# A change to a kernel

A Trainium2 kernel in Tile for eight cores. Each change is traced through the code before it is run; then its result is given, and at the end why.

## The inputs

From the reference program:

~~~python
D_MODEL = 2048
BATCH = 1
SEQ = 256
DEPTH = 1
HEAD_DIM = 128
LRU_BLOCKS = 6
LRU_BD = 128
LRU_W = LRU_BLOCKS * LRU_BD
LRU_C = 8.0
CONV_W = 4
SWA_HEADS = 6
SWA_W = SWA_HEADS * HEAD_DIM
DILATED_PATTERNS = ((128, 1), (512, 4), (2048, 16))
SB_HEADS = 4
SB_W = SB_HEADS * HEAD_DIM
MIX_W = LRU_W + SWA_W + SB_W
IN_W = 2 * LRU_W + 3 * SWA_W + 3 * SB_W
Q_BLOCK = 128
REL_BUCKETS = 32
REL_MAX_DIST = 2048
PEER_HEADS = 8
PEER_NKEYS = 128
PEER_EXPERTS = PEER_NKEYS * PEER_NKEYS
PEER_DQ = 256
PEER_TOPK = 16
TOK_BLOCK = 128
NEG_INF = -1e30
EPS = 1e-6
kernel_name = "hybrid_lru_dilated_stickbreak_peer_block"
_drawn_inputs = setup_float32
def setup_float32(seed: int = 0) -> dict:
    key = jax.random.key(0)
    ks = jax.random.split(key, 24)
    D = D_MODEL
    f32 = jnp.float32
    def nrm(k, shape, s):
        return jax.random.normal(k, shape, f32) * s
    u = jax.random.uniform(ks[13], (DEPTH, LRU_W), f32, minval=0.9, maxval=0.999)
    sig = u ** (1.0 / LRU_C)
    lam = jnp.log(sig) - jnp.log1p(-sig)
    return {
        "x": nrm(ks[0], (BATCH, SEQ, D), 1.0),
        "c": nrm(ks[1], (BATCH, D), 1.0),
        "w_mod": nrm(ks[2], (DEPTH, D, 6 * D), 0.5 * D ** -0.5),
        "b_mod": nrm(ks[3], (DEPTH, 6 * D), 0.02),
        "norm_mix": 1.0 + nrm(ks[4], (DEPTH, D), 0.02),
        "norm_ffn": 1.0 + nrm(ks[5], (DEPTH, D), 0.02),
        "w_in": nrm(ks[6], (DEPTH, D, IN_W), D ** -0.5),
        "conv_w": nrm(ks[7], (DEPTH, CONV_W, LRU_W), CONV_W ** -0.5),
        "conv_b": nrm(ks[8], (DEPTH, LRU_W), 0.02),
        "lru_w_rec": nrm(ks[9], (DEPTH, LRU_BLOCKS, LRU_BD, LRU_BD), LRU_BD ** -0.5),
        "lru_b_rec": nrm(ks[10], (DEPTH, LRU_W), 0.02),
        "lru_w_in": nrm(ks[11], (DEPTH, LRU_BLOCKS, LRU_BD, LRU_BD), LRU_BD ** -0.5),
        "lru_b_in": nrm(ks[12], (DEPTH, LRU_W), 0.02),
        "lru_lambda": lam,
        "rel_bias": nrm(ks[14], (REL_BUCKETS, SWA_HEADS), 0.1),
        "gnorm_lru": 1.0 + nrm(ks[15], (DEPTH, LRU_W), 0.02),
        "gnorm_swa": 1.0 + nrm(ks[16], (DEPTH, SWA_W), 0.02),
        "gnorm_sb": 1.0 + nrm(ks[17], (DEPTH, SB_W), 0.02),
        "w_out": nrm(ks[18], (DEPTH, MIX_W, D), MIX_W ** -0.5),
        "peer_wq": nrm(ks[19], (DEPTH, D, PEER_HEADS * PEER_DQ), D ** -0.5),
        "peer_subkeys": nrm(ks[20], (DEPTH, PEER_HEADS, 2, PEER_NKEYS, PEER_DQ // 2), (PEER_DQ // 2) ** -0.5),
        "peer_u": nrm(ks[21], (DEPTH, PEER_EXPERTS, D), D ** -0.5),
        "peer_v": nrm(ks[22], (DEPTH, PEER_EXPERTS, D), 1.0),
        "final_norm": 1.0 + nrm(ks[23], (D,), 0.02),
    }
def setup_float32(seed=0):
    import zlib
    import numpy as np
    out = dict(_drawn_inputs(seed))
    spreads = {}
    factors = {'norm_mix': 3.73,
     'conv_b': 2.819,
     'lru_b_rec': 31.574,
     'lru_b_in': 24.613,
     'rel_bias': 3.337,
     'gnorm_lru': 96.27,
     'gnorm_swa': 99.625,
     'gnorm_sb': 124.255,
     'final_norm': 23.201,
     'norm_ffn': 18.718}
    for name, (base, spread) in spreads.items():
        noise = np.random.default_rng([zlib.crc32(name.encode()), seed]).standard_normal(out[name].shape)
        drawn = base * np.exp(spread * noise) if base else spread * noise
        out[name] = jnp.asarray(drawn.astype(out[name].dtype))
    for name, factor in factors.items():
        out[name] = (out[name] * factor).astype(out[name].dtype)
    return out
def setup_inputs():
    return {k: jnp.asarray(v).astype(jnp.bfloat16) for k, v in setup_float32(0).items()}
~~~

## The kernel

This version passes the check below. Parts that the changes do not touch are left out, as marked.

~~~python
import numpy as np
import concourse.bass as bass
from concourse import mybir
from concourse.kernels.custom_comms.mesh import (
    tile_mesh_allgather_device,
    tile_mesh_alltoall_device,
    tile_mesh_reducescatter_device,
)
AF = mybir.ActivationFunctionType
ALU = mybir.AluOpType
BF = mybir.dt.bfloat16
F32 = mybir.dt.float32
U32 = mybir.dt.uint32
AX = mybir.AxisListType.X
GROUPS = [list(range(8))]
EPS = 1e-6
SCALE = 128.0 ** -0.5
def input_shard_spec():
    ax = ("core_a", "core_b", "hbm")
    return {
        "w_out": (None, None, ax),
        "peer_wq": (None, None, ax),
        "peer_subkeys": (None, ax, None, None, None),
        "peer_u": (None, ax, None),
        "peer_v": (None, ax, None),
# ... lines 26 to 32 left out
    mult = (d <= 128).astype(int) + ((d % 4 == 0) & (d <= 512)) + ((d % 16 == 0) & (d <= 2048))
# ... lines 34 to 38 left out
def kernel(tc, ins, outs):
    nc = tc.nc
    V, S, P, T = nc.vector, nc.scalar, nc.gpsimd, nc.tensor
    pid = nc.partition_id()
    isB = pid >= 6
    n6 = nc.s_assert_within(pid - isB * 2, 0, 5)
    p2 = nc.s_assert_within((pid - 6) * isB, 0, 1)
# ... lines 46 to 50 left out
    c_iota = nc.inline_tensor(np.tile(np.arange(128, dtype=np.float32), (128, 1)), name="c_iota")
    c_onehot = nc.inline_tensor(onehot_np, name="c_onehot")
    c_maskrow = nc.inline_tensor(maskrow_np, name="c_maskrow")
    c_sbmask = nc.inline_tensor(sbmask_np, name="c_sbmask")
    from contextlib import ExitStack
    es = ExitStack()
    with es:
        cst = es.enter_context(tc.sbuf_pool(name="cst", bufs=1))
        ps = es.enter_context(tc.psum_pool(name="ps", bufs=1))
        dr = es.enter_context(tc.tile_pool(name="dr", bufs=1, space=bass.MemoryType.DRAM))
        def bank(name="mm", bufs=6):
            return ps.tile([128, 512], F32, name="mm", tag="mm", bufs=bufs)
        def tbank():
            return ps.tile([128, 1024], BF, name="tp", tag="tp", bufs=2)
        ident = cst.tile([128, 128], F32, name="ident")
        identb = cst.tile([128, 128], BF, name="identb")
        iota = cst.tile([128, 128], F32, name="iota")
        iotab = cst.tile([128, 128], BF, name="iotab")
        ones = cst.tile([128, 128], F32, name="ones")
        onesb = cst.tile([128, 1], BF, name="onesb")
        mhalf = cst.tile([128, 8], F32, name="mhalf")
        zeros = cst.tile([128, 256], F32, name="zeros")
        par0 = cst.tile([32, 128], BF, name="par0")
        par = cst.tile([32, 128], BF, name="par")
        pv = cst.tile([128, 64], F32, name="pv")
        V.memset(par[:], 0.0)
        V.memset(ones[:], 1.0)
# ... lines 78 to 89 stand in the diff
            return ap.rearrange("(r p) -> r p", p=128)
        D = nc.sync.dma_start
# ... lines 92 to 104 stand in the diff
        G_(out=par[27:29, :], in_=ins["gnorm_sb"][0, bass.ds(p2 * 256, 256)].rearrange("(r p) -> r p", p=128))
        G_(out=par[12:14, :], in_=ins["norm_ffn"][0, bass.ds(pid * 256, 256)].rearrange("(r p) -> r p", p=128))
# ... lines 107 to 129 stand in the diff
                    d.ins, flight[-depth].ins.name,
                    mybir.DependencyInfo(mybir.DependencyClass.Sync, mybir.DependencyReason.DATA),
                    reason="pace",
                )
            flight.append(d)
            return d
# ... lines 136 to 150 stand in the diff
                bulk(wzs[i][:, kk:kk + 4, :, :], win[:, kk:kk + 4, bass.ds(offB[i], 256)].rearrange("p k (a c) -> p k a c", a=2),
                     cond=isB, cond_hint=False)
# ... lines 153 to 176 stand in the diff
        cth = cst.tile([128, 16], F32, name="cth")
        cs2 = cst.tile([128, 16, 2], BF, name="cs2")
        S.activation(cth[:], col(0, 16), AF.Tanh, scale=0.5)
        V.scalar_tensor_tensor(csf[:], cth[:], 1.0, col(0, 16), ALU.add, ALU.mult)
        V.tensor_scalar(csf[:], csf[:], 0.5, None, ALU.mult)
        V.tensor_copy(cs2[:, :, 0], csf[:])
        V.tensor_tensor(cs2[:, :, 1], csf[:], cs2[:, :, 0], ALU.subtract)
        def mod_piece(w, ns, base, dst):
            mp = bank()
            for s in range(ns):
                for j in range(2):
                    o = (s * 2 + j) * 2
                    for k in range(16):
                        T.matmul(mp[:, o:o + 2], w[s][:, k, j * 128:(j + 1) * 128], cs2[:, k, :],
                                 start=(k == 0), stop=(k == 15))
            t = cst.tile([128, ns * 2], F32, name=f"modt{base}")
# ... lines 193 to 206 stand in the diff
            V.tensor_scalar(t[:], ss, 1.0 / nd, EPS, ALU.mult, ALU.add)
# ... lines 208 to 217 stand in the diff
        for tb in range(2):
# ... lines 219 to 225 stand in the diff
                k = k2 * 2 + kk
                for tb in range(2):
                    o = b[:, kk * 256 + tb * 128:kk * 256 + (tb + 1) * 128]
                    T.matmul(o, xt[:, tb, k * 128:(k + 1) * 128], dg[:, tb, 0, :], start=True, stop=False)
# ... lines 230 to 236 stand in the diff
            hf = early.tile([128, 256], F32, name="hf", tag="hf", bufs=4)
            S.activation(hf[:], xnTs[k // 8][:, k % 8, :], AF.Identity, scale=Af[:, k:k + 1], bias=Bf[:, k:k + 1])
# ... lines 239 to 268 stand in the diff
        V.tensor_scalar(sp[:, 2:3], sp[:, 0:1], 4.0, None, ALU.mult)
# ... lines 270 to 276 stand in the diff
            tpb = tbank()
            for s2 in range(blocks):
                T.transpose(tpb[:, s2 * 128:(s2 + 1) * 128], prob[:, s2 * 128:(s2 + 1) * 128], identb[:])
            pT = early.tile([128, 256], BF, name="pT", tag="pT", bufs=3)
            V.tensor_copy(pT[:, 0:blocks * 128], tpb[:, 0:blocks * 128])
            for s2 in range(blocks):
                T.matmul(dst_ps, vN[:, vsel, s2, :], pT[:, s2 * 128:(s2 + 1) * 128],
                         start=(s2 == 0), stop=(s2 == blocks - 1))
# ... lines 285 to 305 stand in the diff
            xcb = early.tile([128, 256], BF, name="xcb")
            V.tensor_copy(xcb[:], xc)
# ... lines 308 to 313 stand in the diff
            S.activation(a_, thr, AF.Exp, scale=sp[:, 1:2], bias=sp[:, 1:2])
            V.scalar_tensor_tensor(gx, thi, 1.0, xc, ALU.add, ALU.mult)
# ... lines 316 to 336 stand in the diff
                V.reduce_max(st[:, 0:1], L[:, 0:n], AX)
                V.tensor_scalar(st[:, 1:2], st[:, 0:1], -1.0, None, ALU.mult)
                S.activation(L[:, 0:n], L[:, 0:n], AF.Exp, bias=st[:, 1:2], accum_out=st[:, 2:3])
                V.reciprocal(st[:, 3:4], st[:, 2:3])
                Pn = early.tile([128, 256], BF, name=f"Pn{tb}")
                V.tensor_scalar(Pn[:, 0:n], L[:, 0:n], st[:, 3:4], None, ALU.mult)
                pv_mm(Pn, 0, ybp[:, tb * 128:(tb + 1) * 128], tb + 1)
            S.activation(ysq[:, 2:4, :].rearrange("p a b -> p (a b)"), ybp[:, 0:256], AF.Square)
            V.tensor_scalar(yab[:, 1, :], ybp[:, 0:256], col(53), None, ALU.mult)
        with role.Else():
            zq, zk, zv = bank(), bank(), bank()
            for i in range(2):
                zT(wt(i), zq[:, i * 256:(i + 1) * 256])
            for i in range(2):
# ... lines 351 to 357 stand in the diff
            S.copy(vN[:].rearrange("p a b c -> p (a b c)"), zv[:])
            for i in range(2):
                ycp = bank()
                for tb in range(2):
                    n = (tb + 1) * 128
                    lc = bank()
                    T.matmul(lc[:, 0:n], qc[:, i * 256 + tb * 128:i * 256 + (tb + 1) * 128], kc[:, i * 256:i * 256 + n], start=True, stop=True)
                    om, cp = fA[2 * (2 * i + tb)], fA[2 * (2 * i + tb) + 1]
                    S.activation(om[:, 0:n], lc[:, 0:n], AF.Tanh, scale=0.5 * SCALE)
                    V.tensor_scalar(om[:, 0:n], om[:, 0:n], -0.5, 0.5, ALU.mult, ALU.add)
                    V.tensor_tensor(om[:, 0:n], om[:, 0:n], sbm[:, tb, 0:n], ALU.max)
                    V.memset(cp[:, n:n + 1], 1.0)
                    V.tensor_tensor_scan(cp[:, 0:n][:, ::-1], om[:, 0:n][:, ::-1], zeros[:, 0:n], 1.0, ALU.mult, ALU.add)
                    Ab = early.tile([128, 256], BF, name="Ab", tag="Ab", bufs=2)
                    V.tensor_tensor(Ab[:, 0:n], cp[:, 1:n + 1], cp[:, 0:n], ALU.subtract)
                    pv_mm(Ab, i, ycp[:, tb * 128:(tb + 1) * 128], tb + 1)
                S.activation(ysq[:, 2 * i:2 * i + 2, :].rearrange("p a b -> p (a b)"), ycp[:, 0:256], AF.Square)
                V.tensor_scalar(yab[:, i, :], ycp[:, 0:256], col(59 + i), None, ALU.mult)
# ... lines 376 to 390 stand in the diff
            b = bank()
            for j in range(2):
                d = cst.tile([128, 128], F32, name="dgt", tag="dgt", bufs=2)
                V.tensor_scalar(d[:], ident[:], c2[:, j:j + 1], None, ALU.mult)
                T.matmul(b[:, j * 128:(j + 1) * 128], ones[:], d[:], start=True, stop=True)
            r = cst.tile([128, 256], F32, name=name)
            S.copy(r[:], b[:, 0:256])
            return r
        g1b = row_bcast(mine2[:, 0:2], "g1b")
# ... lines 400 to 408 stand in the diff
            V.reduce_sum(gs[:, 1, tb:tb + 1], yssall[:, 0:6, 2 + tb], AX)
            V.reduce_sum(gs[:, 2, tb:tb + 1], yssall[:, 6:8, :].rearrange("p r (a t) -> p t r a", t=2)[:, tb], mybir.AxisListType.XY)
        V.tensor_scalar(gs[:, 2, :], gs[:, 2, :], 768.0 / 512.0, None, ALU.mult)
        gr = rstd_of(gs[:].rearrange("p a b -> p (a b)"), 6, 768, "gr")
        x1 = cst.tile([128, 2, 256], F32, name="x1")
        x1s = cst.tile([128, 2], F32, name="x1s")
        ob_c = bank()
        for tb in range(2):
            ob = bank()
            for r in range(6):
                T.matmul(ob[:, 0:256], yaball[:, r, 0, tb * 128:(tb + 1) * 128], wo[:, r, :], start=(r == 0), stop=(r == 5))
            for r in range(6):
                T.matmul(ob[:, 256:512], yaball[:, r, 1, tb * 128:(tb + 1) * 128], wo[:, 6 + r, :], start=(r == 0), stop=(r == 5))
            for h in range(4):
                T.matmul(ob_c[:, tb * 256:(tb + 1) * 256], yaball[:, 6 + h // 2, h % 2, tb * 128:(tb + 1) * 128], wo[:, 12 + h, :], start=(h == 0), stop=(h == 3))
            mx = late0.tile([128, 256], F32, name="mx", tag="mx", bufs=2)
            V.tensor_scalar(mx[:], ob[:, 0:256], gr[:, tb:tb + 1], None, ALU.mult)
            V.scalar_tensor_tensor(mx[:], ob[:, 256:512], gr[:, 2 + tb:3 + tb], mx[:], ALU.mult, ALU.add)
            V.scalar_tensor_tensor(mx[:], ob_c[:, tb * 256:(tb + 1) * 256], gr[:, 4 + tb:5 + tb], mx[:], ALU.mult, ALU.add)
            V.tensor_tensor(mx[:], mx[:], g1b[:], ALU.mult)
            V.tensor_tensor(x1[:, tb, :], mx[:], xs[:, tb, :], ALU.add)
            S.activation(mx[:], x1[:, tb, :], AF.Square, accum_out=x1s[:, tb:tb + 1])
        x1sall = cst.tile([128, 8, 2], F32, name="x1sall")
        tile_mesh_allgather_device(tc, x1sall[:], x1s[:], "R p f -> S p R f", replica_groups=GROUPS)
        x1t = cst.tile([128, 2], F32, name="x1t")
        V.reduce_sum(x1t[:], x1sall[:].rearrange("p r f -> p f r"), AX)
        x1r = rstd_of(x1t[:], 2, 2048, "x1r")
        h2 = late0.tile([128, 2, 256], BF, name="h2")
        h2T = late0.tile([128, 2, 256], BF, name="h2T")
        for tb in range(2):
# ... lines 439 to 481 stand in the diff
                act_ps[0] = bank()
            ap_ = act_ps[0]
            for k in range(16):
                T.matmul(ap_[:, (e % 2) * 256:(e % 2 + 1) * 256], uTs[e // 2][:, e % 2, k, :], h2k[:, k, :], start=(k == 0), stop=(k == 15))
            if e % 2:
                S.activation(actg[:, e - 1:e + 1, :].rearrange("p a b -> p (a b)"), ap_[:], AF.Gelu_apprx_tanh)
        rt = es.enter_context(tc.sbuf_pool(name="rt", bufs=1))
        skT = rt.tile([128, 2, 128], F32, name="skT")
        tps = tbank()
        for cc in range(2):
            T.transpose(tps[:, cc * 128:(cc + 1) * 128], sk[:, cc, :], identb[:])
        V.tensor_copy(skT[:].rearrange("p a b -> p (a b)"), tps[:, 0:256])
        qp = bank()
        for cc in range(2):
            for k in range(16):
                T.matmul(qp[:, cc * 256:(cc + 1) * 256], wq[:, k, cc * 128:(cc + 1) * 128], h2k[:, k, :], start=(k == 0), stop=(k == 15))
        qT = rt.tile([128, 2, 256], F32, name="qT")
        V.tensor_copy(qT[:].rearrange("p a b -> p (a b)"), qp[:])
        scp = bank()
        for tb in range(2):
            for cc in range(2):
                i = tb * 2 + cc
# ... lines 504 to 513 stand in the diff
        for i in range(4):
            s2 = rt.tile([128, 128], F32, name="s2", tag="s2", bufs=2)
            V.max(v16[:, i, 0:8], sc[:, i, :])
            V.match_replace(s2[:], v16[:, i, 0:8], sc[:, i, :], -1e30)
# ... lines 518 to 521 left out
        cand = rt.tile([128, 2, 256], F32, name="cand")
        best = rt.tile([128, 2, 16], F32, name="best")
        pos = rt.tile([128, 2, 16], U32, name="pos")
        for tb in range(2):
            V.tensor_tensor(cand[:, tb, :].rearrange("p (a b) -> p a b", b=16),
                            v16[:, 2 * tb, :].unsqueeze(2).to_broadcast([128, 16, 16]),
                            v16[:, 2 * tb + 1, :].unsqueeze(1).to_broadcast([128, 16, 16]), ALU.add)
            c2 = rt.tile([128, 256], F32, name="c2", tag="c2", bufs=2)
# ... lines 530 to 534 left out
        ab = rt.tile([128, 2, 2, 16], U32, name="ab")
        abf = rt.tile([128, 2, 2, 16], F32, name="abf")
# ... lines 537 to 539 left out
        nb = rt.tile([128, 2, 2], F32, name="nb")
        lst = rt.tile([128, 3, 2, 16], BF, name="lst")
        ge = rt.tile([128, 2, 16], F32, name="ge")
        V.tensor_scalar(nb[:, 0, :], best[:, :, 0], -1.0, None, ALU.mult)
        for tb in range(2):
            S.activation(ge[:, tb, :], best[:, tb, :], AF.Exp, bias=nb[:, 0, tb:tb + 1], accum_out=nb[:, 1, tb:tb + 1])
        rz = rt.tile([128, 2], F32, name="rz")
        V.reciprocal(rz[:], nb[:, 1, :])
        for tb in range(2):
            V.tensor_scalar(lst[:, 2, tb, :], ge[:, tb, :], rz[:, tb:tb + 1], None, ALU.mult)
        for cc in range(2):
            for tb in range(2):
                ohg = rt.tile([128, 16, 16], F32, name="ohg", tag="ohg", bufs=2)
                V.tensor_tensor(ohg[:], abf[:, cc, tb, :].unsqueeze(2).to_broadcast([128, 16, 16]),
                                iota[:, 0:16].unsqueeze(1).to_broadcast([128, 16, 16]), ALU.is_equal)
                V.tensor_tensor(ohg[:], ohg[:], i16f[:, 2 * tb + cc, :].unsqueeze(1).to_broadcast([128, 16, 16]), ALU.mult)
                with nc.allow_low_precision("indices below 128 are exact"):
                    V.reduce_sum(lst[:, cc, tb, :], ohg[:], AX)
        lp = tbank()
# ... lines 559 to 574 stand in the diff
                oh2 = rt.tile([128, 4, 128], BF, name="oh2", tag="oh2", bufs=3)
                gh1 = rt.tile([128, 4, 128], BF, name="gh1", tag="gh1", bufs=3)
            V.tensor_scalar(oh2[:, t % 4, :], iotab[:], lrf[:, 1, t:t + 1], None, ALU.is_equal)
            V.tensor_scalar(gh1[:, t % 4, :], iotab[:], lrf[:, 0, t:t + 1], lrf[:, 2, t:t + 1], ALU.is_equal, ALU.mult)
            T.matmul(gb[:, (t % 4) * 128:(t % 4 + 1) * 128], oh2[:, t % 4, :], gh1[:, t % 4, :], start=True, stop=True)
            if t % 4 == 3:
# ... lines 581 to 629 stand in the diff
~~~

## The check

Each version is built for the chip and then run in the instruction-level simulator with its race detector on. The run must end, and the outputs must be finite and agree with the reference within bounds. A version can fail by a data race, a semaphore race, a deadlock, NaN or inf, wrong values, a read of memory that it has not written, or a refusal by the build. The simulator fills memory that was never written with NaN and refuses most reads of bytes that still belong to an earlier tile. Tile gives a tile its slot at its first write; tiles of one tag take their slots in the order in which the code first writes them, while other ready work may be reordered; a deadlock over slots is found when the kernel is built.

## Change 1, to the kernel above

~~~diff
--- before.py
+++ after.py
@@ -78,12 +78,12 @@
         V.memset(onesb[:], 1.0)
         V.memset(mhalf[:], -0.5)
         V.memset(zeros[:], 0.0)
-        l8p = es.enter_context(tc.sbuf_pool(name="l8p", bufs=5))
-        b8p = es.enter_context(tc.sbuf_pool(name="b8p", bufs=8))
-        def L8(shape, dt=BF):
-            return l8p.tile(shape, dt, name="l8", tag="l8")
-        def B8(shape, dt=BF, tag="b8", bufs=8):
-            return b8p.tile(shape, dt, name=tag, tag=tag, bufs=bufs)
+        l8p = es.enter_context(tc.sbuf_pool(name="l8p", bufs=1))
+        b8p = es.enter_context(tc.sbuf_pool(name="b8p", bufs=1))
+        def SL(slot, shape, dt=BF):
+            return b8p.tile(shape, dt, name=f"s{slot}", tag=f"s{slot}", bufs=1)
+        def LL(slot, shape, dt=BF):
+            return l8p.tile(shape, dt, name=f"l{slot}", tag=f"l{slot}", bufs=1)
         early_cm = tc.sbuf_pool(name="early", bufs=1)
         early = early_cm.__enter__()
         def rows(ap, n):
@@ -92,13 +92,23 @@
         D(out=par0[0:16, :], in_=rows(ins["c"][0], 16))
         D(out=par0[16:32, :], in_=rows(ins["norm_mix"][0], 16))
         D(out=ident[:], in_=c_ident[:, :])
-        xt = L8([128, 2, 2048])
+        xt = LL(0, [128, 2, 2048])
         wmod = ins["w_mod"][0].rearrange("(k p) (s c) -> p k s c", p=128, s=6)
         bmod = ins["b_mod"][0].rearrange("(s c) -> s c", s=6)
         G_ = P.dma_start
-        G_(out=par[0:12, :], in_=bmod[:, bass.ds(pid * 256, 256)].rearrange("s (r p) -> s r p", p=128))
         wrec = cst.tile([128, 128], BF, name="wrec")
         wgin = cst.tile([128, 128], BF, name="wgin")
+        sbm = early.tile([128, 2, 256], F32, name="sbm")
+        relb = cst.tile([32, 1], BF, name="relb")
+        ohb = early.tile([32, 512], BF, name="ohb")
+        mrow = early.tile([1, 512], F32, name="mrow")
+        flip = cst.tile([128, 128], F32, name="flip")
+        sk = cst.tile([128, 2, 128], BF, name="sk")
+        xs = cst.tile([128, 2, 256], BF, name="xs")
+        G_(out=ohb[:], in_=c_onehot[:, :])
+        G_(out=mrow[:], in_=c_maskrow[:, :])
+        G_(out=relb[:], in_=ins["rel_bias"][:, bass.ds(n6, 1)])
+        G_(out=par[0:12, :], in_=bmod[:, bass.ds(pid * 256, 256)].rearrange("s (r p) -> s r p", p=128))
         for i, nm in enumerate(("conv_b", "lru_b_rec", "lru_b_in", "lru_lambda", "gnorm_lru", "gnorm_swa")):
             G_(out=par[16 + i:17 + i, :], in_=ins[nm][0:1, bass.ds(n6 * 128, 128)])
         G_(out=par[23:27, :], in_=ins["conv_w"][0, :, bass.ds(n6 * 128, 128)])
@@ -107,23 +117,9 @@
         G_(out=par[14:16, :], in_=ins["final_norm"][bass.ds(pid * 256, 256)].rearrange("(r p) -> r p", p=128))
         G_(out=wrec[:], in_=ins["lru_w_rec"][0, bass.ds(n6, 1), :, :].rearrange("o j k -> (o j) k"))
         G_(out=wgin[:], in_=ins["lru_w_in"][0, bass.ds(n6, 1), :, :].rearrange("o j k -> (o j) k"))
-        sbm = early.tile([128, 2, 256], F32, name="sbm")
-        relb = cst.tile([32, 1], BF, name="relb")
-        ohb = early.tile([32, 512], BF, name="ohb")
-        mrow = early.tile([1, 512], F32, name="mrow")
-        flip = cst.tile([128, 128], F32, name="flip")
-        sk = cst.tile([128, 2, 128], BF, name="sk")
-        xs = cst.tile([128, 2, 256], BF, name="xs")
-        G_(out=relb[:], in_=ins["rel_bias"][:, bass.ds(n6, 1)])
-        G_(out=ohb[:], in_=c_onehot[:, :])
-        G_(out=mrow[:], in_=c_maskrow[:, :])
         G_(out=flip[:], in_=c_flip[:, :])
-        G_(out=sbm[:], in_=c_sbmask[:, :, :].rearrange("t p s -> p t s"))
-        G_(out=iota[:], in_=c_iota[:, :])
-        G_(out=sk[:], in_=ins["peer_subkeys"][0, 0].rearrange("c k d -> k c d"))
-        G_(out=xs[:], in_=ins["x"][0].rearrange("(t p) d -> p t d", p=128)[:, :, bass.ds(pid * 256, 256)])
         flight = []
-        def bulk(out, in_, depth=3, **kw):
+        def bulk(out, in_, depth=4, **kw):
             d = nc.sync.dma_start(out=out, in_=in_, **kw)
             if len(flight) >= depth:
                 tc.add_manual_dep(
@@ -136,15 +132,15 @@
         for tb in range(2):
             for q in range(2):
                 bulk(xt[:, tb, q * 1024:(q + 1) * 1024], ins["x"][0, tb * 128:(tb + 1) * 128, q * 1024:(q + 1) * 1024])
-        def load_mod(s, **kw):
-            w = B8([128, 16, 256], **kw)
+        def load_mod(s, tl):
+            w = tl([128, 16, 256])
             for kk in range(0, 16, 4):
                 bulk(w[:, kk:kk + 4, :], wmod[:, kk:kk + 4, s, bass.ds(pid * 256, 256)])
             return w
-        wm1 = [load_mod(s, tag="u8", bufs=2) for s in range(2)]
+        wm1 = [load_mod(s, lambda sh, s=s: SL(s, sh)) for s in range(2)]
         win = ins["w_in"][0].rearrange("(k p) c -> p k c", p=128)
-        wzs = [B8([128, 16, 2, 128], tag="n8", bufs=3) for _ in range(3)]
-        offA = [n6 * 128 + 768, n6 * 128, n6 * 128 + 1536, n6 * 128 + 2304, n6 * 128 + 3072]
+        wzs = [SL(6 + i, [128, 16, 2, 128]) for i in range(3)]
+        offA = [n6 * 128, n6 * 128 + 1536, n6 * 128 + 2304, n6 * 128 + 768, n6 * 128 + 3072]
         offB = [p2 * 256 + 3840, p2 * 256 + 4352, p2 * 256 + 4864]
         for i in range(3):
             for kk in range(0, 16, 4):
@@ -153,24 +149,31 @@
         for m in range(5):
             for kk in range(0, 16, 8):
                 bulk(wzs[m // 2][:, kk:kk + 8, m % 2, :], win[:, kk:kk + 8, bass.ds(offA[m], 128)], cond=(pid < 6))
-        wo = L8([128, 16, 256])
+        wo = LL(1, [128, 16, 256])
         wov = ins["w_out"][0].rearrange("(k p) c -> p k c", p=128)
         for kk in range(0, 16, 4):
             bulk(wo[:, kk:kk + 4, :], wov[:, kk:kk + 4, :])
-        wm2 = [load_mod(s) for s in range(2, 5)]
-        wq = L8([128, 16, 256])
+        wm2 = [load_mod(2, lambda sh: SL(12, sh)), load_mod(3, lambda sh: SL(0, sh)), load_mod(4, lambda sh: LL(4, sh))]
+        uv = ins["peer_u"][0].rearrange("(e p) d -> p e d", p=128)
+        vw = ins["peer_v"][0].rearrange("(e p) d -> p e d", p=128)
+        uTs, uns, vvs = {}, {}, {}
+        def load_pair(dst, slot, src, pr):
+            dst[pr] = SL(slot, [128, 2, 2048])
+            for e2 in range(2):
+                for hf_ in range(2):
+                    bulk(dst[pr][:, e2, hf_ * 1024:(hf_ + 1) * 1024], src[:, pr * 2 + e2, hf_ * 1024:(hf_ + 1) * 1024])
+        for pr in range(3):
+            load_pair(uns, 9 + pr, uv, pr)
+        wq = LL(2, [128, 16, 256])
         wqv = ins["peer_wq"][0].rearrange("(k p) c -> p k c", p=128)
         for kk in range(0, 16, 4):
             bulk(wq[:, kk:kk + 4, :], wqv[:, kk:kk + 4, :])
-        wm2.append(load_mod(5))
+        msched = tc.manual_schedule(engines={mybir.EngineType.PE})
+        msched.__enter__()
         V.tensor_copy(identb[:], ident[:])
-        V.tensor_copy(iotab[:], iota[:])
         pt0 = tbank()
         T.transpose(pt0[:, 0:32], par0[:], identb[0:32, 0:32])
         V.tensor_copy(pv[:, 0:32], pt0[:, 0:32])
-        pt = tbank()
-        T.transpose(pt[:, 0:32], par[:], identb[0:32, 0:32])
-        V.tensor_copy(pv[:, 32:64], pt[:, 0:32])
         def col(i, n=1):
             return pv[:, i:i + n]
         csf = cst.tile([128, 16], F32, name="csf")
@@ -193,14 +196,23 @@
             v = mp[:, 0:ns * 4].rearrange("p (a b) -> p a b", b=2)
             V.tensor_tensor(t[:], v[:, :, 0], pv[:, base:base + ns * 2], ALU.add)
             V.tensor_tensor(dst, v[:, :, 1], t[:], ALU.add)
-        mine = cst.tile([128, 4], F32, name="mine")
-        mod_piece(wm1, 2, 32, mine[:])
-        modall = cst.tile([128, 8, 4], F32, name="modall")
-        tile_mesh_allgather_device(tc, modall[:], mine[:], "R p f -> S p R f", replica_groups=GROUPS)
-        Acol = cst.tile([128, 8, 2], F32, name="Acol")
-        Bcol = cst.tile([128, 8, 2], F32, name="Bcol")
-        V.scalar_tensor_tensor(Acol[:], modall[:, :, 2:4], 1.0, col(16, 16).rearrange("p (a b) -> p a b", b=2), ALU.add, ALU.mult)
-        V.tensor_copy(Bcol[:], modall[:, :, 0:2])
+        def f32t(name, shape, pool=early):
+            return pool.tile(shape, F32, name=name)
+        bb = bank()
+        T.matmul(bb[0:1, :], relb[:], ohb[:], start=True, stop=True)
+        V.tensor_tensor(mrow[:], bb[0:1, :], mrow[:], ALU.add)
+        bscr = dr.tile([1, 512], F32, name="bscr")
+        G_(out=bscr[:], in_=mrow[:])
+        M = f32t("M", [128, 2, 256])
+        Mr = f32t("Mr", [128, 2, 256])
+        for tb in range(2):
+            base = bscr[:]
+            src = bass.AP(tensor=base.tensor, offset=base.offset + 128 - tb * 128, ap=[[1, 128], [1, 256]])
+            G_(out=Mr[:, tb, :], in_=src)
+        G_(out=iota[:], in_=c_iota[:, :])
+        G_(out=sbm[:], in_=c_sbmask[:, :, :].rearrange("t p s -> p t s"))
+        G_(out=xs[:], in_=ins["x"][0].rearrange("(t p) d -> p t d", p=128)[:, :, bass.ds(pid * 256, 256)])
+        G_(out=sk[:], in_=ins["peer_subkeys"][0, 0].rearrange("c k d -> k c d"))
         def rstd_of(ss, width, nd, name):
             t = cst.tile([128, width], F32, name=name + "v")
             r = cst.tile([128, width], F32, name=name)
@@ -208,10 +220,11 @@
             P.tensor_tensor(r[:], t[:], mhalf[:, 0:width], ALU.pow)
             return r
         xss = cst.tile([128, 2], F32, name="xss")
-        hhi = B8([128, 16, 256])
+        hhi = SL(4, [128, 16, 256])
+        xsq2 = hhi[:].rearrange("p a b -> p (a b)")[:, 2048:4096]
         xsq = hhi[:].rearrange("p a b -> p (a b)")[:, 0:2048]
-        for tb in range(2):
-            S.activation(xsq, xt[:, tb, :], AF.Square, accum_out=xss[:, tb:tb + 1])
+        S.activation(xsq, xt[:, 0, :], AF.Square, accum_out=xss[:, 0:1])
+        V.scalar_tensor_tensor(xsq2, xt[:, 1, :], 1.0, xt[:, 1, :], ALU.mult, ALU.mult, accum_out=xss[:, 1:2])
         xr = rstd_of(xss[:], 2, 2048, "xr")
         dgf = early.tile([128, 2, 128], F32, name="dgf")
         dg = early.tile([128, 2, 2, 128], BF, name="dg")
@@ -219,7 +232,7 @@
             V.tensor_scalar(dgf[:, tb, :], ident[:], xr[:, tb:tb + 1], None, ALU.mult)
             V.tensor_copy(dg[:, tb, 0, :], dgf[:, tb, :])
             V.tensor_tensor(dg[:, tb, 1, :], dgf[:, tb, :], dg[:, tb, 0, :], ALU.subtract)
-        xnTs = [B8([128, 8, 256], F32) for _ in range(2)]
+        xnTs = [SL(2 + i, [128, 8, 256], F32) for i in range(2)]
         for k2 in range(8):
             b = bank()
             for kk in range(2):
@@ -230,7 +243,22 @@
                     T.matmul(o, xt[:, tb, k * 128:(k + 1) * 128], dg[:, tb, 1, :], start=False, stop=True)
             dst = xnTs[k2 // 4][:, (k2 % 4) * 2:(k2 % 4) * 2 + 2, :].rearrange("p a b -> p (a b)")
             (S.copy if k2 % 2 else V.tensor_copy)(dst, b[:])
-        hlo = B8([128, 16, 256])
+        pt = tbank()
+        T.transpose(pt[:, 0:32], par[:], identb[0:32, 0:32])
+        V.tensor_copy(pv[:, 32:64], pt[:, 0:32])
+        V.tensor_copy(iotab[:], iota[:])
+        mine = cst.tile([128, 4], F32, name="mine")
+        mod_piece(wm1, 2, 32, mine[:])
+        modall = cst.tile([128, 8, 4], F32, name="modall")
+        tile_mesh_allgather_device(tc, modall[:], mine[:], "R p f -> S p R f", replica_groups=GROUPS)
+        Acol = cst.tile([128, 8, 2], F32, name="Acol")
+        Bcol = cst.tile([128, 8, 2], F32, name="Bcol")
+        V.scalar_tensor_tensor(Acol[:], modall[:, :, 2:4], 1.0, col(16, 16).rearrange("p (a b) -> p a b", b=2), ALU.add, ALU.mult)
+        V.tensor_copy(Bcol[:], modall[:, :, 0:2])
+        mb = bank()
+        T.matmul(mb[:], flip[:], Mr[:].rearrange("p a b -> p (a b)"), start=True, stop=True)
+        S.copy(M[:].rearrange("p a b -> p (a b)"), mb[:])
+        hlo = SL(5, [128, 16, 256])
         Af = Acol[:].rearrange("p a b -> p (a b)")
         Bf = Bcol[:].rearrange("p a b -> p (a b)")
         for k in range(16):
@@ -239,30 +267,14 @@
             V.tensor_scalar(hhi[:, k, :], xnTs[k // 8][:, k % 8, :], Af[:, k:k + 1], Bf[:, k:k + 1], ALU.mult, ALU.add)
             P.tensor_tensor(hlo[:, k, :], hf[:], hhi[:, k, :], ALU.subtract)
         def zT(w, o, lo=None):
-            src = hhi if lo is None else hlo
+            src = hlo if lo else hhi
             for k in range(16):
-                T.matmul(o, w[:, k, :], src[:, k, :], start=(k == 0 and lo is None), stop=(k == 15 and lo is not False))
+                T.matmul(o, w[:, k, :], src[:, k, :], start=(k == 0 and not lo), stop=(k == 15 and lo is not False))
         def zN(w, o):
             for tb in range(2):
                 for k in range(16):
                     T.matmul(o[:, tb * 128:(tb + 1) * 128], hhi[:, k, tb * 128:(tb + 1) * 128], w[:, k, :],
                              start=(k == 0), stop=(k == 15))
-        def f32t(name, shape, pool=early):
-            return pool.tile(shape, F32, name=name)
-        bb = bank()
-        T.matmul(bb[0:1, :], relb[:], ohb[:], start=True, stop=True)
-        V.tensor_tensor(mrow[:], bb[0:1, :], mrow[:], ALU.add)
-        bscr = dr.tile([1, 512], F32, name="bscr")
-        S.dma_start(out=bscr[:], in_=mrow[:])
-        M = f32t("M", [128, 2, 256])
-        Mr = f32t("Mr", [128, 2, 256])
-        for tb in range(2):
-            base = bscr[:]
-            src = bass.AP(tensor=base.tensor, offset=base.offset + 128 - tb * 128, ap=[[1, 128], [1, 256]])
-            S.dma_start(out=Mr[:, tb, :], in_=src)
-        mb = bank()
-        T.matmul(mb[:], flip[:], Mr[:].rearrange("p a b -> p (a b)"), start=True, stop=True)
-        S.copy(M[:].rearrange("p a b -> p (a b)"), mb[:])
         sp = cst.tile([128, 4], F32, name="sp")
         S.activation(sp[:, 0:1], col(51), AF.Softplus, scale=-1.0)
         V.tensor_scalar(sp[:, 1:2], sp[:, 0:1], -4.0, None, ALU.mult)
@@ -270,7 +282,8 @@
         hb = cst.tile([128, 2], F32, name="hb")
         V.tensor_scalar(hb[:], pv[:, 49:51], 0.5, None, ALU.mult)
         ysq = early.tile([128, 4, 128], BF, name="ysq")
-        yab = cst.tile([128, 2, 256], BF, name="yab")
+        yabx = cst.tile([128, 520], BF, name="yabx")
+        yab = yabx[:, 0:512].rearrange("p (a f) -> p a f", a=2)
         vN = early.tile([128, 2, 2, 128], BF, name="vN")
         fA = [f32t(f"fA{i}", [128, 264]) for i in range(11)]
         def pv_mm(prob, vsel, dst_ps, blocks):
@@ -285,21 +298,12 @@
         def wt(m):
             return wzs[m // 2][:, :, m % 2, :]
         with tc.If(pid < 6) as role:
-            z_l = bank()
-            zT(wt(0), z_l[:, 256:512])
-            zT(wt(1), z_l[:, 0:256])
-            z_b = bank()
-            zT(wt(2), z_b[:, 0:256], lo=None)
-            zT(wt(3), z_b[:, 256:512], lo=None)
-            z_b2 = bank()
-            for i in range(2):
-                for k in range(16):
-                    T.matmul(z_b2[:, i * 256:(i + 1) * 256], wt(2 + i)[:, k, :], hlo[:, k, :], start=(k == 0), stop=(k == 15))
-            z_v = bank()
-            zN(wt(4), z_v[:, 0:256])
+            z_l, z_b, z_v = bank(), bank(), bank()
+            zT(wt(0), z_l[:, 0:256])
+            zT(wt(1), z_b[:, 0:256], lo=False)
+            zT(wt(1), z_b[:, 0:256], lo=True)
             xc, thr, thi, a_, tl, gx, u_, gg = (t[:, 0:256] for t in fA[0:8])
             xa = z_l[:, 0:256]
-            S.activation(gg, z_l[:, 256:512], AF.Gelu_apprx_tanh)
             V.tensor_scalar(xc, xa, col(58), col(48), ALU.mult, ALU.add)
             for sft in range(1, 4):
                 V.scalar_tensor_tensor(xc[:, sft:], z_l[:, 0:256 - sft], col(58 - sft), xc[:, sft:], ALU.mult, ALU.add)
@@ -308,6 +312,19 @@
             gp = bank()
             T.matmul(gp[:, 0:256], wrec[:], xcb[:], start=True, stop=True)
             T.matmul(gp[:, 256:512], wgin[:], xcb[:], start=True, stop=True)
+            qkT = f32t("qkT", [128, 512])
+            S.copy(qkT[:, 0:256], z_b[:, 0:256])
+            zT(wt(2), z_b[:, 256:512], lo=False)
+            zT(wt(2), z_b[:, 256:512], lo=True)
+            V.tensor_copy(qkT[:, 256:512], z_b[:, 256:512])
+            zT(wt(3), z_l[:, 256:512])
+            lbs = []
+            for tb in range(2):
+                n = (tb + 1) * 128
+                lb = bank()
+                T.matmul(lb[:, 0:n], qkT[:, tb * 128:(tb + 1) * 128], qkT[:, 256:256 + n], start=True, stop=True)
+                lbs.append(lb)
+            zN(wt(4), z_v[:, 0:256])
             S.activation(thr, gp[:, 0:256], AF.Tanh, scale=0.5, bias=hb[:, 0:1])
             S.activation(tl, thr, AF.Tanh, scale=sp[:, 2:3], bias=sp[:, 2:3])
             S.activation(thi, gp[:, 256:512], AF.Tanh, scale=0.5, bias=hb[:, 1:2])
@@ -316,21 +333,17 @@
             V.tensor_tensor(u_, a_, a_, ALU.mult)
             V.scalar_tensor_tensor(u_, u_, 1.0, tl, ALU.add, ALU.mult)
             S.activation(u_, u_, AF.Sqrt)
+            S.activation(gg, z_l[:, 256:512], AF.Gelu_apprx_tanh)
             V.scalar_tensor_tensor(u_, u_, 0.5, gx, ALU.mult, ALU.mult)
             V.tensor_tensor_scan(xc, a_, u_, 0.0, ALU.mult, ALU.add)
             V.tensor_tensor(gx, xc, gg, ALU.mult)
             S.activation(ysq[:, 0:2, :].rearrange("p a b -> p (a b)"), gx, AF.Square)
             V.tensor_scalar(yab[:, 0, :], gx, col(52), None, ALU.mult)
-            qkT = f32t("qkT", [128, 512])
-            zbl = f32t("zbl", [128, 512])
             S.copy(vN[:, 0, :, :].rearrange("p b c -> p (b c)"), z_v[:, 0:256])
-            S.copy(zbl[:], z_b2[:])
-            V.tensor_tensor(qkT[:], z_b[:], zbl[:], ALU.add)
             ybp = bank()
             for tb in range(2):
                 n = (tb + 1) * 128
-                lb = bank()
-                T.matmul(lb[:, 0:n], qkT[:, tb * 128:(tb + 1) * 128], qkT[:, 256:256 + n], start=True, stop=True)
+                lb = lbs[tb]
                 L = fA[8 + tb]
                 st = f32t(f"st{tb}", [128, 4])
                 V.scalar_tensor_tensor(L[:, 0:n], lb[:, 0:n], SCALE, M[:, tb, 0:n], ALU.mult, ALU.add)
@@ -351,7 +364,7 @@
                 zT(wt(2 + i), zk[:, i * 256:(i + 1) * 256])
             for i in range(2):
                 zN(wt(4 + i), zv[:, i * 256:(i + 1) * 256])
-            qc = f32t("qc", [128, 512])
+            qc = f32t("qkT", [128, 512])
             kc = f32t("kc", [128, 512])
             V.tensor_copy(qc[:], zq[:])
             S.copy(kc[:], zk[:])
@@ -376,15 +389,13 @@
         sp_ = bank()
         for i in range(4):
             T.matmul(sp_[:, i:i + 1], ysq[:, i, :], onesb[:], start=True, stop=True)
-        yss = cst.tile([128, 4], F32, name="yss")
-        V.tensor_copy(yss[:], sp_[:, 0:4])
-        yssall = cst.tile([128, 8, 4], F32, name="yssall")
-        late0 = cst
-        yaball = L8([128, 8, 2, 256])
-        tile_mesh_allgather_device(tc, yssall[:], yss[:], "R p f -> S p R f", replica_groups=GROUPS)
-        tile_mesh_allgather_device(tc, yaball[:], yab[:], "R p a f -> S p R a f", replica_groups=GROUPS)
+        V.tensor_copy(yabx[:, 512:520].bitcast(F32), sp_[:, 0:4])
+        yabx_all = LL(3, [128, 8, 520])
+        yaball = yabx_all[:, :, 0:512].rearrange("p r (a f) -> p r a f", a=2)
+        tile_mesh_allgather_device(tc, yabx_all[:], yabx[:], "R p f -> S p R f", replica_groups=GROUPS)
         mine2 = cst.tile([128, 6], F32, name="mine2")
         mod_piece(wm2[:3], 3, 36, mine2[:])
+        wm3 = [load_mod(5, lambda sh: SL(12, sh))]
         A2c = cst.tile([128, 2], F32, name="A2c")
         V.scalar_tensor_tensor(A2c[:], mine2[:, 4:6], 1.0, col(44, 2), ALU.add, ALU.mult)
         def row_bcast(c2, name):
@@ -400,9 +411,22 @@
         B2b = row_bcast(mine2[:, 2:4], "B2b")
         A2b = row_bcast(A2c[:], "A2b")
         fnb = row_bcast(col(46, 2), "fnb")
-        mine3 = cst.tile([128, 2], F32, name="mine3")
-        mod_piece(wm2[3:], 1, 42, mine3[:])
-        g2b = row_bcast(mine3[:], "g2b")
+        yssall = cst.tile([128, 8, 4], F32, name="yssall")
+        late0 = cst
+        V.tensor_copy(yssall[:], yabx_all[:, :, 512:520].bitcast(F32))
+        def u_transpose(e):
+            if e % 2 == 0:
+                uTs[e // 2] = SL(e // 2, [128, 2, 16, 128])
+            un = uns[e // 2][:, e % 2, :]
+            for half in range(2):
+                tpb = tbank()
+                for kk in range(8):
+                    k = half * 8 + kk
+                    T.transpose(tpb[:, kk * 128:(kk + 1) * 128], un[:, k * 128:(k + 1) * 128], identb[:])
+                dst = uTs[e // 2][:, e % 2, half * 8:(half + 1) * 8, :].rearrange("p a b -> p (a b)")
+                S.copy(dst, tpb[:])
+            if e % 2 and e // 2 + 3 < 8:
+                load_pair(uns, 9 + (e // 2) % 3, uv, e // 2 + 3)
         gs = cst.tile([128, 3, 2], F32, name="gs")
         for tb in range(2):
             V.reduce_sum(gs[:, 0, tb:tb + 1], yssall[:, 0:6, tb], AX)
@@ -439,43 +463,20 @@
             t = late0.tile([128, 256], F32, name="h2t", tag="h2t", bufs=2)
             V.scalar_tensor_tensor(t[:], x1[:, tb, :], x1r[:, tb:tb + 1], A2b[:], ALU.mult, ALU.mult)
             V.tensor_tensor(h2[:, tb, :], t[:], B2b[:], ALU.add)
+        for e in range(0, 4):
+            u_transpose(e)
         tph = tbank()
         for j in range(2):
             for tb in range(2):
                 T.transpose(tph[:, j * 256 + tb * 128:j * 256 + (tb + 1) * 128], h2[:, tb, j * 128:(j + 1) * 128], identb[:])
         V.tensor_copy(h2T[:].rearrange("p a b -> p (a b)"), tph[:, 0:512])
-        h2all = L8([128, 8, 2, 256])
+        h2all = LL(4, [128, 8, 2, 256])
         tile_mesh_allgather_device(tc, h2all[:], h2T[:], "R p a f -> S p R a f", replica_groups=GROUPS)
         early_cm.__exit__(None, None, None)
+        for e in range(4, 6):
+            u_transpose(e)
         h2k = h2all[:].rearrange("p r a f -> p (r a) f")
-        msched = tc.manual_schedule(engines={mybir.EngineType.PE})
-        msched.__enter__()
-        uTs, vvs = [], []
-        uv = ins["peer_u"][0].rearrange("(e p) d -> p e d", p=128)
-        vw = ins["peer_v"][0].rearrange("(e p) d -> p e d", p=128)
-        uns = []
-        for e in range(16):
-            if e % 2 == 0:
-                uns.append(B8([128, 2, 2048], tag="n8", bufs=3))
-            for hf_ in range(2):
-                bulk(uns[-1][:, e % 2, hf_ * 1024:(hf_ + 1) * 1024], uv[:, e, hf_ * 1024:(hf_ + 1) * 1024])
-        def u_transpose(e):
-            if e % 2 == 0:
-                uTs.append(B8([128, 2, 16, 128], tag="u8", bufs=2))
-            un = uns[e // 2][:, e % 2, :]
-            for half in range(2):
-                tpb = tbank()
-                for kk in range(8):
-                    k = half * 8 + kk
-                    T.transpose(tpb[:, kk * 128:(kk + 1) * 128], un[:, k * 128:(k + 1) * 128], identb[:])
-                dst = uTs[e // 2][:, e % 2, half * 8:(half + 1) * 8, :].rearrange("p a b -> p (a b)")
-                S.copy(dst, tpb[:])
-        for e in range(16):
-            if e % 2 == 0:
-                vvs.append(B8([128, 2, 2048]))
-            for hf_ in range(2):
-                bulk(vvs[e // 2][:, e % 2, hf_ * 1024:(hf_ + 1) * 1024], vw[:, e, hf_ * 1024:(hf_ + 1) * 1024])
-        actg = L8([128, 16, 256])
+        actg = LL(0, [128, 16, 256])
         act_ps = {}
         def expert_act(e):
             if e % 2 == 0:
@@ -504,10 +505,19 @@
                 T.matmul(scp[:, i * 128:(i + 1) * 128], qT[:, cc, tb * 128:(tb + 1) * 128], skT[:, cc, :], start=True, stop=True)
         sc = rt.tile([128, 4, 128], F32, name="sc")
         V.tensor_copy(sc[:].rearrange("p a b -> p (a b)"), scp[:])
-        for e in range(8):
-            u_transpose(e)
-            if e:
-                expert_act(e - 1)
+        mine3 = cst.tile([128, 2], F32, name="mine3")
+        mod_piece(wm3, 1, 42, mine3[:])
+        g2b = row_bcast(mine3[:], "g2b")
+        load_pair(vvs, 8, vw, 0)
+        def step(e):
+            if e + 6 < 16:
+                u_transpose(e + 6)
+            expert_act(e)
+            nxt = {4: (1, 12), 5: (2, 11), 6: (3, 0), 7: (4, 9), 8: (5, 1), 9: (6, 10), 10: (7, 2)}.get(e)
+            if nxt:
+                load_pair(vvs, nxt[1], vw, nxt[0])
+        for e in range(5):
+            step(e)
         v16 = rt.tile([128, 4, 16], F32, name="v16")
         i16 = rt.tile([128, 4, 16], U32, name="i16")
         i16f = rt.tile([128, 4, 16], F32, name="i16f")
@@ -559,16 +569,15 @@
         for s in range(3):
             for tb in range(2):
                 T.transpose(lp[0:16, s * 256 + tb * 128:s * 256 + (tb + 1) * 128], lst[:, s, tb, :], identb[:])
-        for e in range(8, 14):
-            u_transpose(e)
-            expert_act(e - 1)
+        for e in range(5, 8):
+            step(e)
         lT = rt.tile([16, 3, 256], BF, name="lT")
         V.tensor_copy(lT[:].rearrange("p a b -> p (a b)"), lp[0:16, 0:768])
         lr = rt.tile([128, 3, 32], BF, name="lr")
         tile_mesh_alltoall_device(tc, lr[:], lT[:], "R k s (S t) -> S (R k) s t", replica_groups=GROUPS)
         lrf = rt.tile([128, 3, 32], F32, name="lrf")
         V.tensor_copy(lrf[:], lr[:])
-        gsd = L8([128, 8, 16, 32])
+        gsd = LL(1, [128, 8, 16, 32])
         for t in range(32):
             if t % 4 == 0:
                 gb = bank()
@@ -581,49 +590,56 @@
                 (S.copy if t % 8 == 7 else V.tensor_copy)(
                     gsd[:, :, :, t - 3:t + 1].rearrange("p s i t -> p t (s i)"),
                     gb[:].rearrange("p (t x) -> p t x", t=4))
-        for e in range(14, 16):
-            u_transpose(e)
-        grc = L8([128, 8, 16, 32])
+                if t // 4 in (1, 2, 4, 5):
+                    step({1: 8, 2: 9, 4: 10, 5: 11}[t // 4])
+        grc = LL(2, [128, 8, 16, 32])
         tile_mesh_alltoall_device(tc, grc[:], gsd[:], "R p S i t -> S p R i t", replica_groups=GROUPS)
-        for e in range(13, 16):
-            expert_act(e)
+        for e in range(12, 16):
+            step(e)
         for e in range(16):
             V.tensor_tensor(actg[:, e, :].rearrange("p (r t) -> p r t", t=32), actg[:, e, :].rearrange("p (r t) -> p r t", t=32),
                             grc[:, :, e, :], ALU.mult)
-        ypart = L8([128, 2, 2048])
+        ypart = LL(3, [128, 2, 2048])
         yr = rt.tile([128, 2, 256], BF, name="yr")
-        for tb in range(2):
-            if tb == 0:
-                ybs = [bank() for _ in range(4)]
-                for e in range(16):
-                    for dc in range(4):
-                        T.matmul(ybs[dc][:], actg[:, e, 0:128], vvs[e // 2][:, e % 2, dc * 512:(dc + 1) * 512], start=(e == 0), stop=(e == 15))
-            for dc in range(4):
-                if tb:
-                    yb_ = bank()
-                    for e in range(16):
-                        T.matmul(yb_[:], actg[:, e, 128:256], vvs[e // 2][:, e % 2, dc * 512:(dc + 1) * 512], start=(e == 0), stop=(e == 15))
-                else:
-                    yb_ = ybs[dc]
-                (S.copy if dc % 2 else V.tensor_copy)(ypart[:, tb, dc * 512:(dc + 1) * 512], yb_[:])
-            tile_mesh_reducescatter_device(tc, yr[:, tb, :], ypart[:, tb, :], "R p (S d) -> S p d", replica_groups=GROUPS, op=ALU.add)
-        msched.__exit__(None, None, None)
+        oall = LL(4, [128, 2, 8, 256])
         fss = rt.tile([128, 2], F32, name="fss")
-        for tb in range(2):
+        ov = outs[0][0].rearrange("(t p) (r d) -> p t r d", p=128, r=8)
+        def vcols(e, h, q):
+            return vvs[e // 2][:, e % 2, :].rearrange("p (s h c) -> p h s c", h=2, c=128)[:, h, q * 4:(q + 1) * 4, :]
+        def rs(tb, h):
+            src = ypart[:, tb, :].rearrange("p (h x) -> p h x", h=2)
+            tile_mesh_reducescatter_device(tc, yr[:, tb, h * 128:(h + 1) * 128], src[:, h, :], "R p (S d) -> S p d", replica_groups=GROUPS, op=ALU.add)
+        def finish_block(tb):
             t = rt.tile([128, 256], F32, name="ft", tag="ft", bufs=2)
             V.tensor_tensor(t[:], yr[:, tb, :], g2b[:], ALU.mult)
             V.tensor_tensor(x1[:, tb, :], x1[:, tb, :], t[:], ALU.add)
             S.activation(t[:], x1[:, tb, :], AF.Square, accum_out=fss[:, tb:tb + 1])
-        fall = rt.tile([128, 8, 2], F32, name="fall")
-        tile_mesh_allgather_device(tc, fall[:], fss[:], "R p f -> S p R f", replica_groups=GROUPS)
-        ftt = rt.tile([128, 2], F32, name="ftt")
-        V.reduce_sum(ftt[:], fall[:].rearrange("p r f -> p f r"), AX)
-        fr = rstd_of(ftt[:], 2, 2048, "fr")
-        ofin = rt.tile([128, 2, 256], BF, name="ofin")
-        for tb in range(2):
-            V.scalar_tensor_tensor(ofin[:, tb, :], x1[:, tb, :], fr[:, tb:tb + 1], fnb[:], ALU.mult, ALU.mult)
-        oall = L8([128, 8, 2, 256])
-        tile_mesh_allgather_device(tc, oall[:], ofin[:], "R p t d -> S p R t d", replica_groups=GROUPS)
-        ov = outs[0][0].rearrange("(t p) (r d) -> p r t d", p=128, r=8)
-        for tb in range(2):
-            nc.sync.dma_start(out=ov[:, :, tb, :], in_=oall[:, :, tb, :])
+            fall = rt.tile([128, 8, 1], F32, name=f"fall{tb}")
+            tile_mesh_allgather_device(tc, fall[:], fss[:, tb:tb + 1], "R p f -> S p R f", replica_groups=GROUPS)
+            ftt = rt.tile([128, 1], F32, name=f"ftt{tb}")
+            V.reduce_sum(ftt[:], fall[:].rearrange("p r f -> p f r"), AX)
+            fr = rstd_of(ftt[:], 1, 2048, f"fr{tb}")
+            ofin = rt.tile([128, 256], BF, name=f"ofin{tb}")
+            V.scalar_tensor_tensor(ofin[:], x1[:, tb, :], fr[:], fnb[:], ALU.mult, ALU.mult)
+            tile_mesh_allgather_device(tc, oall[:, tb, :, :], ofin[:], "R p d -> S p R d", replica_groups=GROUPS)
+            nc.sync.dma_start(out=ov[:, tb, :, :], in_=oall[:, tb, :, :])
+        ybs = [bank() for _ in range(4)]
+        for e in range(16):
+            for q in range(4):
+                T.matmul(ybs[q][:], actg[:, e, 0:128], vcols(e, q // 2, q % 2), start=(e == 0), stop=(e == 15))
+        for q in range(4):
+            (S.copy if q % 2 else V.tensor_copy)(ypart[:, 0, q * 512:(q + 1) * 512], ybs[q][:])
+        rs(0, 0)
+        rs(0, 1)
+        yb1 = []
+        for q in range(4):
+            b = bank()
+            for e in range(16):
+                T.matmul(b[:], actg[:, e, 128:256], vcols(e, q // 2, q % 2), start=(e == 0), stop=(e == 15))
+            (S.copy if q % 2 else V.tensor_copy)(ypart[:, 1, q * 512:(q + 1) * 512], b[:])
+            if q == 0:
+                finish_block(0)
+            if q % 2:
+                rs(1, q // 2)
+        msched.__exit__(None, None, None)
+        finish_block(1)
~~~

### Trace

1. Hunks in order.
 - Pools: `L8`/`B8` become per-slot tags, `SL` (s0–s12) and `LL` (l0–l4), each with bufs=1.
 - Small loads: order on the Pool queue changes, and iota, sbm, xs and sk move later.
 - `bulk` depth goes from 3 to 4. `offA` is permuted.
 - `load_pair` is added. PE manual scheduling starts before the first transpose.
 - The bias table moves earlier, with its DMAs on Pool. Second x square sum moves to VectorE. The `modall` gather follows the xnT loop.
 - The meaning of `zT`'s `lo` changes (`lo=False` now reads hhi), and the A branch is reordered.
 - `yab` and yss merge into `yabx` [128,520], so one gather replaces two.
 - u transposes and vv loads are spread over `step(e)`. The tail is split into column halves and per-block finishing.

2. Space. Before: 5 + 8 + 2 + 3 = 18 slots of 8192 B. Now: s0–s12 and l0–l4, again 18. Only l3 grows, to 8·520·2 = 8320 B, +128 B. `yabx` adds 16 B over `yab`, and `zbl` (2048 B) and `yss` go. Nothing here pushes toward the limit.

3. Slot successions, which must follow first-write order and must not wait on PE work that itself waits for the new tile, directly or through other work.
 - s0: wm1[0], wm2[1], uTs[0], vvs[3]. s1: wm1[1], uTs[1], vvs[5]. s2: xnTs[0], uTs[2], vvs[7]. s3: xnTs[1], uTs[3]. s4: hhi, uTs[4]. s5: hlo, uTs[5].
 - s6 and s7: wzs, uTs[6], uTs[7]. s8: wzs[2], vvs[0]. s12: wm2[0], wm3, vvs[1].
 - s9: uns 0, 3, 6, then vvs[4]. s10: uns 1, 4, 7, then vvs[6]. s11: uns 2, 5, then vvs[2].

 Is vvs[4] at step 7 too early? uns[6] is read by `u_transpose(12)` (step 6) and `u_transpose(13)` (step 7, before the load). vvs[6] at step 9 follows `u_transpose(15)` in that step. vvs[2] at step 5 follows `u_transpose(11)`. vvs[3] at step 6 follows `expert_act(1)`; vvs[5] at step 8 follows act 3; vvs[7] at step 10 follows act 5. Every `vvs` predecessor's last PE read precedes the load in code.

4. l slots: l0 xt then actg; l1 wo then gsd; l2 wq then grc; l3 yabx_all then ypart; l4 wm2[2], h2all, oall. oall's first write comes in `finish_block(0)`, after `expert_act(15)`, the last read of h2all. The order of readers is respected.

5. Does the SP stream block itself? The first waiting bulk is wm2[1] into s0, which needs `mod_piece(wm1)`. PE reaches it after par0, xt, wm1 and Pool's par loads, all issued earlier or elsewhere. uns[3] is queued after wm3, whose s12 frees at `mod_piece(wm2[:3])`, earlier in PE order than `u_transpose(0)`. The depth-4 edge only points backward, and what PE needs up to `mod_piece(wm1)` is issued ahead of wm2[1] or on Pool's queue, so there is no cycle.

6. PE order with PSUM. In the A branch first writes go z_l, z_b, gp, lb0, lb1, z_v: six `mm` banks. A seventh, ybp, needs one freed. gp is freed by thr and thi, and lb0 by the `L` operation; neither needs a later matmul. `lp` holds one of two tp banks across steps 5–7, and its reader `lT` waits only on `lp`. `act_ps` beside `gb` takes two. `ybs` takes four, then `b` may take the rest. No wait circle forms.

7. `zT` flags: `lo=False` gives src hhi, start at k=0 and no stop; `lo=True` gives src hlo, no start, stop at k=15. The second group in z_b starts after the first finished. The Trainium skill's PSUM page says `first_mm` clears bits over the whole bank and keeps data, so z_b[0:256] survives. Likewise z_l[256:512] starts after the z_l[0:256] group closed. Engine reads of the same bank are serialized against PE by the bank tracking.

8. `offA` against use. wt(0) is n6·128 (xa, z_l low), wt(1) 1536 (q), wt(2) 2304 (k), wt(3) 768 (gate, `gg` reads z_l high), wt(4) v. Both halves of `qkT` are written before the lbs matmuls. In the Else branch, `qc` under the name "qkT" may share a slot with the If branch's tile, whose accessors all lie in the other branch.

9. Moved reads. iotab's copy follows iota's DMA; pt follows all par DMAs; mod_piece base 32 follows the pv[32:64] copy; `M` is written through mb before the If. `Mr` reads bscr up to 128+127+255 = 510 < 512, through an AP carrying bscr's tensor, so the write-then-read dependency is on that tensor. hhi holds xsq and xsq2 in disjoint halves; later writes to hhi order behind both.

10. `V.scalar_tensor_tensor(xsq2, ..., accum_out=xss[:, 1:2])`: does it sum? The Trainium skill says an accumulator output is an accumulator read but does not give this form's reduction. A sum is what the call intends; this stays a residual risk.

11. `yabx[:, 512:520].bitcast(F32)` is 4 floats at byte 1024, aligned. The gathered row is 1040 B, also a multiple of 4. Both halves of yab are written in either role, and the tail before the gather.

12. Tail columns. `vcols` views 2048 as (s=8, h=2, c=128) and selects [128,4,128], 512 columns, one bank. ypart column h·1024 + q'·512 + s'·128 + c gives rank S = 4q'+s', columns S·256 + h·128 + c, matching `yr[:, tb, h*128:(h+1)*128]`. The moving operand is 3-D against a 2-D output of equal count; the printed lines show no rule against it. `finish_block(0)` follows both rs(0,·); `finish_block(1)` follows rs(1,1). g2b is written before the steps, from wm3 and pv[42:44].

13. `early_cm.__exit__` and `tc.If` now fall inside the manual PE schedule. Builder behaviour there is not shown, and PE's program order is consistent through both.

14. Weighing: the riskiest access is the reuse of s9–s11 by vvs, closed by `u_transpose(e + 6)` running before `load_pair(vvs, ...)` in `step`. Residual risks are the accumulate form, the 3-D moving operand and the manual schedule around the If. No traced line fails, so a pass is forecast.

Verdict before the run: it passes the check (chance of passing: 75 in 100).

### Result

The version produced NaN or inf.

~~~text
concourse.bass_interp.WorkerFailure: Worker process crashed during simulation: 3 (exit code 1), 7 (exit code 1)
Worker 3 raised bass_rust.NonfiniteError: yabx_562 has 2 nan elements, 0.0030048076923076925%
(The other workers' errors are in this exception's `raised`, and on stderr.)
~~~

## Trying a fix

Worker 3's message names `yabx_562` with 2 NaN elements. The tile holds 128 x 520 = 66560 bf16 elements, and 2/66560 is the printed 0.0030048%, so the whole tile was examined as bf16. `yabx[:, 512:520].bitcast(F32)` puts four fp32 sums in each row of this BF tile. The low half of a finite fp32 number is mantissa bits; as bf16 it is a NaN when its exponent field is all ones, about one pattern in 256. With 512 sums about two such halves are expected. Step 11 checked only alignment. The message gives no details for worker 7. A repair must make every element of the gathered tile a finite bf16 and keep the sums accurate. A bf16 head and remainder fit the same eight columns, as `cs2` does; the receiver adds them. No other printed line bitcasts.

~~~diff
--- before.py
+++ after.py
@@ -390,5 +390,6 @@
         for i in range(4):
             T.matmul(sp_[:, i:i + 1], ysq[:, i, :], onesb[:], start=True, stop=True)
-        V.tensor_copy(yabx[:, 512:520].bitcast(F32), sp_[:, 0:4])
+        V.tensor_copy(yabx[:, 512:516], sp_[:, 0:4])
+        V.tensor_tensor(yabx[:, 516:520], sp_[:, 0:4], yabx[:, 512:516], ALU.subtract)
         yabx_all = LL(3, [128, 8, 520])
         yaball = yabx_all[:, :, 0:512].rearrange("p r (a f) -> p r a f", a=2)
@@ -414,5 +415,5 @@
         yssall = cst.tile([128, 8, 4], F32, name="yssall")
         late0 = cst
-        V.tensor_copy(yssall[:], yabx_all[:, :, 512:520].bitcast(F32))
+        V.tensor_tensor(yssall[:], yabx_all[:, :, 512:516], yabx_all[:, :, 516:520], ALU.add)
         def u_transpose(e):
             if e % 2 == 0:
~~~

Columns 512 to 515 hold rounded sums and 516 to 519 their remainders, all finite, so the bf16 view has no accidental NaN. The pair keeps roughly sixteen significant bits, ample for `rstd_of`. The subtraction has one PSUM input, tile sizes stay the same, and the single gather remains. What weighs against it is whatever the early stop hid: the reduction of the `xsq2` accumulator, the slot reuse by `vvs`, and the column halves of the tail. Chance of passing: 81 in 100.

The patched version passed the check.

The run confirms that the head and remainder pass the check; the patched version was not run on a chip. They keep the single gather, but give up exact fp32 sums and add one VectorE instruction. The patch only quiets the check: the failing version read the same bytes back as F32, which loses nothing. "NaN when its exponent field is all ones" needs a nonzero mantissa too, else it is inf. "No other printed line bitcasts" overlooks the `yssall` copy, patched too. "A repair must" is too strong: an F32 tile with the finite bf16 pairs viewed inside it should also do. "Step 11 checked only alignment" leaves out that it also checked the row size and that every column is written.

## Why change 1 failed

The count in the message fits this rule: where finiteness is judged on an operand that is read, it is judged in the dtype of the view it is read through, here BF for `yabx[:]`. The instruction that tripped it is not named; likely it is the gather, which reads `yabx[:]` with no bitcast, while the copy from `sp_` only writes `yabx`. Before the change the sums had their own F32 tile, `yss`. On a chip this packing would harm nothing: the sums are read back only as F32, so only the checker objects.

The trace in hindsight. Step 11 says nothing false but leaves the deciding question out. It met `yabx[:, 512:520].bitcast(F32)` and checked alignment ("4 floats at byte 1024, aligned"), row size and that the tile is written. It did not ask how the fp32 bytes read as bf16 in a run that must find no NaN. The BF declaration and the fp32 contents were both in the printed lines.

Step 14 is false where it says "No traced line fails": the line of step 11 does. It left this place out of its residual risks and named slot reuse as the riskiest access. The slot tables in steps 3 and 4 hold on a recount. The three doubts it did list, `accum_out=xss[:, 1:2]`, the 3-D moving operand from `vcols`, and the manual schedule around `tc.If`, all remain in the patched version, which passed, so none was a fault for this check.

To carry over. When a change packs fp32 values into a bf16 tile through a bitcast, check whether the low halves can read as NaN or inf in the dtype of any view through which an instruction or a DMA reads them; without a bitcast that is the tile's declared dtype. Splitting each value into a bf16 head and remainder avoids this at some cost in precision. Declaring the tile F32 and viewing finite bf16 pairs inside it should avoid it without that cost: the upper bf16 of each pair gives the fp32 exponent, so the pair reads as finite.
